# A change to a kernel

A Trainium2 kernel in raw Bass for eight cores. Each change is traced through the code before it is run; then its result is given, and at the end why.

## The inputs

From the reference program:

~~~python
D_MODEL = 1024
BATCH = 1
SEQ = 512
DEPTH = 2
GRID_W = 64
HA = 8
DA = 64
QB = 128
T5_BUCKETS = 32
T5_MAX_DIST = 128
HB = 16
DB = D_MODEL // HB
NA_ROWS = 8
NA_COLS = 16
D_FF = 2816
PLE_DIM = 256
EPS = 1e-6
kernel_name = "hybrid_diffattn_natten_macaron_encoder"
_drawn_inputs = setup_inputs
def setup_inputs(seed: int = 0) -> dict:
    key = jax.random.key(seed)
    ks = jax.random.split(key, 24)
    n_a = (DEPTH + 1) // 2
    n_b = DEPTH // 2
    f32 = jnp.float32
    nrm = lambda k, shape, s: (jax.random.normal(k, shape, f32) * s)
    return {
        "x": nrm(ks[0], (BATCH, SEQ, D_MODEL), 1.0),
        "p": nrm(ks[1], (DEPTH, BATCH, SEQ, PLE_DIM), 1.0),
        "norm_gains": 1.0 + nrm(ks[2], (DEPTH, 4, D_MODEL), 0.02),
        "w_ffn_in": nrm(ks[3], (DEPTH, 2, D_MODEL, 2 * D_FF), D_MODEL ** -0.5),
        "w_ffn_out": nrm(ks[4], (DEPTH, 2, D_FF, D_MODEL), D_FF ** -0.5),
        "t5_table": nrm(ks[5], (T5_BUCKETS, HA), 0.1),
        "a_w_qkv": nrm(ks[6], (n_a, D_MODEL, 3 * D_MODEL), D_MODEL ** -0.5),
        "a_w_o": nrm(ks[7], (n_a, HA * 2 * DA, D_MODEL), D_MODEL ** -0.5),
        "a_q_gain": 1.0 + nrm(ks[8], (n_a, DA), 0.02),
        "a_k_gain": 1.0 + nrm(ks[9], (n_a, DA), 0.02),
        "a_lambda": nrm(ks[10], (n_a, 4, DA), 0.1),
        "a_subln_gain": 1.0 + nrm(ks[11], (n_a, 2 * DA), 0.02),
        "b_w_qkv": nrm(ks[12], (n_b, D_MODEL, 3 * D_MODEL), D_MODEL ** -0.5),
        "b_w_o": nrm(ks[13], (n_b, HB * DB, D_MODEL), D_MODEL ** -0.5),
        "b_q_gain": 1.0 + nrm(ks[14], (n_b, DB), 0.02),
        "b_k_gain": 1.0 + nrm(ks[15], (n_b, DB), 0.02),
        "b_rpb": nrm(ks[16], (n_b, HB, 2 * NA_ROWS - 1, 2 * NA_COLS - 1), 0.1),
        "w_ple_gate": nrm(ks[17], (DEPTH, D_MODEL, D_MODEL), D_MODEL ** -0.5),
        "b_ple_gate": nrm(ks[18], (DEPTH, D_MODEL), 0.01),
        "w_ple_proj": nrm(ks[19], (DEPTH, PLE_DIM, D_MODEL), PLE_DIM ** -0.5),
    }
def setup_inputs(seed=0):
    import zlib
    import numpy as np
    out = dict(_drawn_inputs(seed))
    spreads = {}
    factors = {'a_q_gain': 5.059,
     'a_k_gain': 4.429,
     'a_subln_gain': 4.496,
     'b_q_gain': 8.0,
     'b_k_gain': 8.0,
     'b_rpb': 20.034,
     'b_ple_gate': 38.0}
    for name, (base, spread) in spreads.items():
        noise = np.random.default_rng([zlib.crc32(name.encode()), seed]).standard_normal(out[name].shape)
        drawn = base * np.exp(spread * noise) if base else spread * noise
        out[name] = __import__('jax').numpy.asarray(drawn.astype(out[name].dtype))
    for name, factor in factors.items():
        out[name] = (out[name] * factor).astype(out[name].dtype)
    return out
~~~

## The kernel

This version passes the check below. Parts that the changes do not touch are left out, as marked.

~~~python
import math
from contextlib import ExitStack
import numpy as np
import concourse.bass as bass
from concourse import mybir
F32 = mybir.dt.float32
F32R = mybir.dt.float32r
ALU = mybir.AluOpType
ACT = mybir.ActivationFunctionType
CORES = 8
P = 128
D = 1024
S = 512
# ... lines 14 to 16 left out
GRID_W = 64
ROWS = S // GRID_W
# ... lines 19 to 24 left out
DT = D // P
FT = FF // P
PT = PLE // P
MASKED = -1e30
LAMBDA_INIT = 0.8 - 0.6 * math.exp(0.0)
OWN_C = GRID_W // CORES
LEFT_C = NA_COLS // 2
WIN_C = LEFT_C + OWN_C + NA_COLS // 2 - 1
W = ROWS * WIN_C
O = ROWS * OWN_C
# ... lines 35 to 40 stand in the diff
KQ = S + W
FULL, WIN, OWN = "full", "win", "own"
MODE_IN = [FULL, WIN, WIN]
WIDTH = {FULL: S, WIN: W}
MODE_NORM = [FULL, FULL, WIN, WIN, WIN, WIN]
SLOT = DT * P
RING, RING_WIN, SPARE = 4, 8, 7
LO_AHEAD, LO_AHEAD_GATE = 5, 4
IN2_FIRST = 6
# ... lines 50 to 53 left out
STEP = 256
# ... lines 55 to 57 left out
def _stage(key, sizes, raw):
    FIRST[key] = len(CHUNKS)
    for n in sizes:
        CHUNKS.append((n, raw))
for _l in range(2):
    for _j in range(2):
# ... lines 64 to 68 left out
        else:
            _stage(("out", _f), [b - a for a, b in zip(OUT_CUTS, OUT_CUTS[1:])] * DT, _raw)
# ... lines 71 to 76 left out
N_CHUNKS = len(CHUNKS)
# ... lines 78 to 88 left out
HI_COUNT = {}
for _n in range(N_SPLIT):
    if not CHUNKS[_n][1]:
        HI_COUNT[_n] = len(HI_COUNT) + 1
# ... lines 93 to 108 left out
PLACE, RAW_BEFORE, HI_BEFORE, TURN = [], [], [], []
_last, _turns = {}, {}
for _n in range(N_CHUNKS):
# ... lines 112 to 115 left out
    PLACE.append(_at)
# ... lines 117 to 142 left out
def trunk(nc, ins, out):
    base = (nc.sbuf_base + 31) // 32 * 32
    with ExitStack() as ctx:
        def sem(name):
            return ctx.enter_context(nc.semaphore(name))
        cursor = [base]
        def place(name, shape, dt, at=None):
            cur = cursor if at is None else at
            t = nc.alloc_sbuf_tensor_at(name, shape, dt, offset=cur[0])
            cur[0] += -(-int(np.prod(shape[1:])) * 4 // 32) * 32
            return t
        w_buf = []
        w_raw = []
        def triple(i, cur):
            at = [(cursor if cur is None else cur)[0] + SLOT * 4]
            w_raw.append([place(f"w_raw{i}_{part}", (P, SLOT), F32, at) for part in (1, 2)])
            w_buf.append([place(f"w_raw{i}", (P, SLOT), F32, cur),
                          place(f"w_hi{i}", (P, SLOT), F32R, cur),
                          place(f"w_lo{i}", (P, SLOT), F32R, cur)])
        for i in range(RING):
# ... lines 163 to 169 stand in the diff
        lam = place("lam", (P, 8), F32)
        pace = place("pace", (P, 1), F32)
        row_max = place("row_max", (P, 2, 2), F32)
        neg_max = place("neg_max", (P, 2, 2), F32)
        row_sum = place("row_sum", (P, 2, 2), F32)
        inv_sum = place("inv_sum", (P, 2, 2), F32)
        inv_tok = place("inv_tok", (P, 4), F32)
        own_sums = place("own_sums", (P, 2), F32)
        own_root = place("own_root", (P, 2), F32)
        own_y2 = place("own_y2", (P, 2), F32)
        own_inv = place("own_inv", (P, 2), F32)
        inv_rms = place("inv_rms", (P, S), F32)
# ... lines 182 to 189 stand in the diff
            triple(i, extra)
        assert extra[0] == cursor[0]
        shared = cursor[0]
        c = [shared]
        act_hi = place("act_hi", (P, FT, S), F32R, c)
        act_lo = place("act_lo", (P, FT, S), F32R, c)
        tail = c[0]
        g_full = [place(f"g_full{i}", (P, S), F32, c) for i in range(2)]
        u_full = [place(f"u_full{i}", (P, S), F32, c) for i in range(2)]
# ... lines 199 to 201 left out
        lam_in = place("lam_in", (P, 4 * DH), F32, [shared + (2 * FT - 1) * S * 4])
        c = [shared]
        v_a = place("v_a", (P, 4, D), F32, c)
        o_a = place("o_a", (P, DT, W), F32, c)
        c = [shared + max(c[0] - shared, FT * W2 * 4 + (DT * W + DT * W2) * 4)]
# ... lines 207 to 209 left out
        k_hi = place("k_hi", (P, S), F32R, c)
        k_lo = place("k_lo", (P, S), F32R, c)
        q_hi = place("q_hi", (P, W), F32R, c)
        q_lo = place("q_lo", (P, W), F32R, c)
        s_a = [place(f"s_a{i}", (P, 2, S), F32, c) for i in range(2)]
# ... lines 215 to 218 left out
        c = [shared + (4 * D + DT * W2) * 4]
        bias_a = [place(f"bias_a{i}", (P, S), F32, c) for i in range(2)]
        assert c[0] <= shared + (FT * W2 + DT * W + DT * W2) * 4
        c = [shared]
        act_w = place("act_w", (P, FT, W2), F32R, c)
        c_own = [shared]
# ... lines 225 to 227 left out
        w_spare = [place(f"w_spare{i}", (P, SLOT), F32, c_own) for i in range(SPARE - 2)]
# ... lines 229 to 236 left out
        w_spare += [place(f"w_spare{i}", (P, SLOT), F32, own_at) for i in range(SPARE - 2, SPARE)]
# ... lines 238 to 255 left out
        q_sum = place("q_sum", (P, DT), F32, c)
        q_y2 = place("q_y2", (P, DT), F32, c)
        s_b = [place(f"s_b{i}", (P, FAST), F32, c) for i in range(2)]
        at_b = [place(f"at_b{i}", (P, 2, P), F32, c) for i in range(2)]
        o_b = place("o_b", (P, DT, P), F32, c)
        h_t = place("h_t", (P, HALF), F32, c)
        x_o = place("x_o", (P, DT, O), F32, c)
        p_o = place("p_o", (P, PT, O), F32, c)
        ends.append(c[0])
        assert max(ends) <= nc.sbuf_usable_end, (max(ends), nc.sbuf_usable_end)
# ... lines 266 to 273 stand in the diff
        w_in = {(i, part): sem(f"w_in{i}_{part}") for i in range(RING_WIN) for part in range(3)}
        w_in.update({("spare", i): sem(f"w_in_spare{i}") for i in range(SPARE)})
        own_consts_in = sem("own_consts_in")
        eps_set = sem("eps_set")
        warm_set = sem("warm_set")
        gains_scaled = sem("gains_scaled")
        lam_step = sem("lam_step")
        lam_exp = sem("lam_exp")
        v_half_done = sem("v_half_done")
        pads_set = sem("pads_set")
        hi_ready = sem("hi_ready")
        lo_pool = sem("lo_pool")
        lo_dve = sem("lo_dve")
# ... lines 287 to 337 left out
        for l in range(2):
# ... lines 339 to 345 left out
            X.append({n: sem(f"{n}_{'AB'[l]}") for n in names})
        def window(t):
            return t.rearrange("p (r c) -> p r c", c=GRID_W)[:, :, 0:WIN_C]
        def rows(t, cols):
            return t.rearrange("p (r c) -> p r c", c=cols)
# ... lines 351 to 354 left out
        def split_wait(eng, n):
            eng.wait_ge(lo_dve if n in BY_DVE else lo_pool, LO_COUNT[n])
        def raw_of(n):
            i, part = PLACE[n]
            if i == "spare":
                return w_spare[part][:]
            return w_buf[i][0][:] if part == 0 else w_raw[i][part - 1][:]
        class Ahead:
            hi = 0
            lo = 0
        def split_hi(act, upto):
            while Ahead.hi <= min(upto, N_SPLIT - 1):
                n = Ahead.hi
                Ahead.hi += 1
                if CHUNKS[n][1]:
                    continue
                i, size = PLACE[n][0], CHUNKS[n][0] * P
                act.wait_ge(w_in[PLACE[n]], 16 * TURN[n])
                if HI_BEFORE[n] is not None:
                    act.wait_ge(chunk_done, HI_BEFORE[n] + 1)
                act.copy(w_buf[i][1][:, 0:size], w_buf[i][0][:, 0:size]).then_inc(hi_ready, 1)
        def low(eng, n, done):
            i, size = PLACE[n][0], CHUNKS[n][0] * P
            eng.wait_ge(hi_ready, HI_COUNT[n])
# ... lines 379 to 384 stand in the diff
                Ahead.lo += 1
                if n in BY_DVE and not CHUNKS[n][1]:
                    low(dve, n, lo_dve)
        def ahead_of(n):
            if n < N_WIN - RING:
                return n + RING
            if N_WIN <= n < N_WIN + 3:
                return n + LO_AHEAD
            return n + RING_WIN - 1
        def weights_wait(pe, n):
            if CHUNKS[n][1]:
                pe.wait_ge(w_in[PLACE[n]], 16 * TURN[n])
            else:
                split_wait(pe, n)
        def block(pe, mode, bank, n, b, x, first, last):
            i = PLACE[n][0]
            cols = slice(b * P, (b + 1) * P)
            hi, lo = w_buf[i][1][:, cols], w_buf[i][2][:, cols]
            if mode == WIN:
                pe.matmul(ps[:, bank, 0:W2], hi, x[:, 0:W2], start=first, stop=False)
                return pe.matmul(ps[:, bank, 0:W], lo, x[:, 0:W], start=False, stop=last)
            block_high(pe, bank, n, b, x, first)
            return block_low(pe, bank, n, b, x, last)
        def block_high(pe, bank, n, b, x, first):
            hi = w_buf[PLACE[n][0]][1][:, b * P:(b + 1) * P]
            pe.matmul(ps[:, bank, :], hi, x[0], start=first, stop=False)
            pe.matmul(ps[:, bank, :], hi, x[1], start=False, stop=False)
        def block_low(pe, bank, n, b, x, last):
            lo = w_buf[PLACE[n][0]][2][:, b * P:(b + 1) * P]
            return pe.matmul(ps[:, bank, :], lo, x[0], start=False, stop=last)
        def side_copy(act, key, src):
# ... lines 416 to 422 left out
            act.copy(dst, src).then_inc(side_ready, 1)
# ... lines 424 to 445 left out
        def norm_act_high(act, nu, m):
            gain = gains[:, nu * DT + m:nu * DT + m + 1]
# ... lines 448 to 473 left out
        def norm_dve_low(dve, nu, m):
            n = nu * DT + m
            gain, src = gains[:, n:n + 1], h_of(nu)[:, m, :]
            hi, lo = x_parts(nu, m)
            dve.wait_ge(xh_ready, n + 1)
            dve.scalar_tensor_tensor(out=lo, in0=src, scalar=gain, in1=hi.bitcast(F32),
                                     op0=ALU.mult, op1=ALU.subtract).then_inc(xl_ready, 1)
            if nu == 1:
                dve.wait_ge(xwh_ready, m + 1)
                dve.scalar_tensor_tensor(out=rows(xw_a[:, m, W:W2], WIN_C), in0=window(src),
                                         scalar=gain,
                                         in1=rows(xw_a[:, m, 0:W].bitcast(F32), WIN_C),
                                         op0=ALU.mult, op1=ALU.subtract).then_inc(xwl_ready, 1)
# ... lines 487 to 509 left out
            dve.tensor_tensor(inv_rms[:, 0:n], a, b, ALU.mult).then_inc(inv_ready, 1)
            dve.wait_ge(inv_ready, 3 * nu + 3)
        def sum_bank(nu):
            return B_SUM_ATTN if nu in (1, 5) else B_SUM
        def norm_pe(pe, nu):
            n = WIDTH[MODE_NORM[nu]]
            if nu == 0:
                pe.wait_ge(consts_in, CONSTS)
            pe.wait_ge(sq_added, DT * (nu + 1))
            pe.matmul(ps[:, sum_bank(nu), 0:n], ones, sum_sq[:, 0:n], start=True, stop=True
# ... lines 520 to 526 stand in the diff
            if MODE_IN[f] == FULL:
                return act_hi[:, k, :], act_lo[:, k, :]
            return act_w[:, k, :]
        def act_parts(f, i):
            if MODE_IN[f] == FULL:
                return act_hi[:, i, :], act_lo[:, i, :]
            return act_w[:, i, 0:W], act_w[:, i, W:W2]
        def ffn_in_pe(pe, f):
            n0, nu, mode = FIRST["in", f], NU_IN[f], MODE_IN[f]
            def products(u, k0, k1):
                bank = (B_G, B_U)[u % 2] + u // 2 % 2
                for k in range(k0, k1):
# ... lines 539 to 542 left out
            elif IN_EARLY[f]:
                for k in range(DT - 1):
                    x_wait(pe, nu, k)
                    for u in IN_EARLY[f]:
                        if k == 0:
                            weights_wait(pe, n0 + u)
# ... lines 549 to 551 left out
                            elif bank in WO_BANK:
                                pe.wait_ge(h_new, H0["wo", 0] + WO_BANK.index(bank) + 1)
                        products(u, k, k + 1)
            x_wait(pe, nu, DT - 1)
            for u in range(2 if f == 0 else 0, 2 * FT):
                if u in IN_EARLY[f]:
                    mm = products(u, DT - 1, DT)
                elif f == 0 and u == 2:
                    weights_wait(pe, n0 + u)
# ... lines 561 to 563 left out
                else:
                    weights_wait(pe, n0 + u)
                    if u >= 4:
                        pe.wait_ge(scaled, f * 2 * FT + u - 3)
                    mm = products(u, 0, DT)
                mm.then_inc(chunk_done, 1)
                if f > 0 and u == 1:
                    norm_pe(pe, nu)
        def warm_pe(pe):
            pe.wait_ge(warm_set, 1)
            for _ in range(WARM):
                pe.matmul(ps[:, B_WARM, 0:P], inv_rms[:, 0:P], inv_rms[:, 0:P], start=True,
                          stop=True)
# ... lines 577 to 597 stand in the diff
        def ffn_in_act(act, f):
            n0, nu, mode = FIRST["in", f], NU_IN[f], MODE_IN[f]
            g_buf, u_buf = ffn_buffers(f)
            split_hi(act, n0 + (RING if f <= 1 else IN2_FIRST) - 1)
            norm_act_end(act, nu)
            act.preload_act_table_set("silu_and_others")
            def high(p):
                act.wait_ge(prod_ready, f * FT + p + 1)
                act.copy(act_parts(f, p)[0], u_buf[p % 2][:]).then_inc(act_hi_ready, 1)
            for p in range(FT):
                s, pair = p % 2, f * FT + p
                for part, bank in ((0, B_G + s), (1, B_U + s)):
# ... lines 610 to 613 left out
                    if part == 1 and p > 0:
                        high(p - 1)
                    split_hi(act, ahead_of(n0 + u))
                act.wait_ge(scaled, 2 * pair + 1)
                act.activation(g_buf[s][:], g_buf[s][:], ACT.Silu).then_inc(silu_ready, 1)
            high(FT - 1)
        def ffn_in_dve(dve, f):
# ... lines 621 to 623 left out
            if mode == WIN:
                split_lo(dve, n0 + RING - 1)
# ... lines 626 to 635 left out
            def rest(p):
                hi, lo = act_parts(f, p)
                dve.wait_ge(act_hi_ready, f * FT + p + 1)
                dve.tensor_tensor(lo, u_buf[p % 2][:], hi.bitcast(F32), ALU.subtract
                                  ).then_inc(act_lo_ready, 1)
            for p in range(FT):
# ... lines 642 to 644 left out
                for part, buf, bank in ((0, g_buf, B_G + s), (1, u_buf, B_U + s)):
# ... lines 646 to 655 left out
                    split_lo(dve, n0 + u + LO_AHEAD)
# ... lines 657 to 671 left out
        def lambda_dve(dve):
            dve.wait_ge(lam_exp, 1)
            dve.tensor_tensor(lam[:, 4:5], lam[:, 2:3], lam[:, 3:4], ALU.subtract
# ... lines 675 to 679 left out
        def ffn_out_pe(pe, f):
            n0, mode = FIRST["out", f], MODE_IN[f]
            for m in range(DT):
                for q in range(4):
                    n = n0 + 4 * m + q
                    weights_wait(pe, n)
# ... lines 686 to 697 left out
        def ffn_out_act(act, f):
            n0, nu, mode = FIRST["out", f], NU_IN[f] + 1, MODE_IN[f]
            for m in range(DT):
                n = n0 + 4 * m
                for q in range(4):
                    split_hi(act, ahead_of(n + q) - 2)
# ... lines 704 to 708 left out
                if f == 1 and m == DT // 2:
                    act.wait_ge(p_in[0], 16)
                    act.copy(pw[:, :, 0:W], p_raw[:]).then_inc(p_hi_ready, 1)
# ... lines 712 to 728 left out
        def ffn_out_dve(dve, f):
            n0, nu = FIRST["out", f], NU_IN[f] + 1
            for m in range(DT):
                split_lo(dve, n0 + 4 * m + RING_WIN - 3)
                residual_dve(dve, "out", f, m, B_OUT + m % 2, 0.5)
                norm_dve(dve, nu, m)
                if f == 1 and m == DT // 2:
                    dve.wait_ge(p_hi_ready, 1)
                    dve.tensor_tensor(pw[:, :, W:W2], p_raw[:], pw[:, :, 0:W].bitcast(F32),
                                      ALU.subtract).then_inc(p_lo_ready, 1)
        def gate_pe(pe):
            n0, nu = FIRST["proj", 0], 3
            pe.wait_ge(p_lo_ready, 1)
            for m in range(DT):
                n = n0 + m // 4
                if m % 4 == 0:
                    weights_wait(pe, n)
# ... lines 746 to 752 left out
            for m in range(DT):
                weights_wait(pe, n0 + m)
# ... lines 755 to 763 left out
        def gate_act(act):
            n0, nu = FIRST["gate", 0], 3
            for m in range(DT):
# ... lines 767 to 771 left out
                split_hi(act, n0 + 3 + m // 2)
# ... lines 773 to 777 left out
            for m in range(DT + 2):
# ... lines 779 to 788 left out
                if m < DT:
                    split_hi(act, ahead_of(n0 + m))
        def gate_dve(dve):
# ... lines 792 to 794 left out
            split_lo(dve, n0 + LO_AHEAD_GATE - 1)
# ... lines 796 to 803 left out
            for m in range(DT + 2):
# ... lines 805 to 816 left out
                split_lo(dve, n0 + m + LO_AHEAD_GATE)
        def wo_part(pe, m, k0, k1):
            w = raw_of(N_WO + m)
            if k0 == 0:
                weights_wait(pe, N_WO + m)
            for k in range(k0, k1):
# ... lines 823 to 832 left out
        def wo_pe(pe):
# ... lines 834 to 845 left out
            for m in range(WO_EARLY + 2, DT):
                before = WO_BANK.index(WO_BANK[m])
# ... lines 848 to 850 left out
        def wo_act(act):
            nu = 2
            for m in range(DT):
                act.wait_ge(h_new, H0["wo", 0] + m + 1)
                norm_act(act, nu, m)
                split_hi(act, N_WIN + min(m, RING))
        def wo_dve(dve):
            for m in range(DT + 1):
# ... lines 859 to 862 left out
                if m >= 2:
                    split_lo(dve, N_WIN + min(m - 1, RING))
        def kq_pe(pe, t, which):
            n0, x = KQV[0, "kq", t], X[0]
            n = n0 + which
            weights_wait(pe, n)
# ... lines 869 to 885 left out
        def v_sums(part, j):
            width = V_PARTS[0][part][1]
            at = j % 2 * width if width < S else 0
            return ps[:, V_BANKS[part][j], at:at + width]
        def v_cols(part):
            a, width = V_PARTS[0][part]
            return slice(a, a + width)
        def v_done(l, part):
            return KQV[l, "v", part] + V_PARTS[l][part][1] // P
        def values_pe(pe, part, tiles, done=True):
            n0, width = KQV[0, "v", part], V_PARTS[0][part][1]
            per = SLOT // width
            chunks = range(DT // per)
            def products(c, j):
                _, hi, lo = w_buf[PLACE[n0 + c][0]]
                for kk in range(per):
# ... lines 902 to 904 left out
                    cols = slice(kk * width, (kk + 1) * width)
                    dst = v_sums(part, j)
                    pe.matmul(dst, a, hi[:, cols], start=k == 0, stop=False)
                    pe.matmul(dst, b, hi[:, cols], start=False, stop=False)
                    mm = pe.matmul(dst, a, lo[:, cols], start=False, stop=k == DT - 1)
                return mm
            if width == S:
                for c in chunks:
                    weights_wait(pe, n0 + c)
                    for j in tiles:
# ... lines 915 to 917 left out
            for j in tiles:
                for c in chunks:
                    weights_wait(pe, n0 + c)
                    mm = products(c, j)
                    if done and j == tiles[-1]:
# ... lines 923 to 925 left out
        INV_COLS = ([slice(j * P, (j + 1) * P) for j in range(4)],
                    [slice(0, P), slice(P, P + O), slice(P - O, P + O)])
        def turn_inv_pe(pe, l):
            pe.wait_ge(inv_ready, 3 * (4 * l + 1) + 3)
            for j, cols in enumerate(INV_COLS[l]):
                mm = pe.transpose(ps[0:cols.stop - cols.start, 2, j * P:(j + 1) * P],
                                  inv_rms[:, cols], ident)
# ... lines 933 to 963 left out
        K_WIDTH = (S, W)
        def head_sums_pe(pe, l, t):
            x, (_, sq, _) = X[l], qk_of(l, t)
# ... lines 967 to 971 left out
            if l == 0:
                pe.matmul(ps[:, 2, :], head_ones, sq[:, 0:S], start=True, stop=True)
                mm = pe.matmul(ps[:, 3, 0:W], head_ones, sq[:, S:KQ], start=True, stop=True)
# ... lines 975 to 977 left out
        def head_sums_of(l):
            return ps_flat[:, 2 * S:2 * S + (KQ, W)[l]]
        def head_square_act(act, l, t):
            x, (qk, sq, _) = X[l], qk_of(l, t)
            act.wait_ge(x["taken"], (2, 1)[l] * (t + 1))
            act.activation(sq[:], qk[:], ACT.Square).then_inc(x["head_sq"], 1)
        def head_rsqrt_act(act, l, t):
            x, (_, sq, y2) = X[l], qk_of(l, t)
# ... lines 986 to 992 left out
        def head_newton_dve(dve, l, t):
            x, (_, sq, y2) = X[l], qk_of(l, t)
# ... lines 995 to 1001 left out
        def take_a_dve(dve, t, which):
            x, n = X[0], KQV[0, "kq", t]
            if which == 0:
# ... lines 1005 to 1007 left out
                dve.tensor_tensor(qk_a[t % 2][:, 0:S], ps[:, 0, :], inv_rms[:], ALU.mult
                                  ).then_inc(x["taken"], 1)
            else:
                q = qk_a[t % 2][:, S:KQ]
# ... lines 1012 to 1017 left out
        def head_gains_a_dve(dve, t):
            x, (qk, sq, _) = X[0], qk_of(0, t)
            for cols, g in ((slice(0, S), 1), (slice(S, KQ), 0)):
                dve.scalar_tensor_tensor(out=qk[:, cols], in0=qk[:, cols],
                                         scalar=head_gains[:, g:g + 1], in1=sq[:, cols],
                                         op0=ALU.mult, op1=ALU.mult).then_inc(x["qk_normed"], 1)
        def qk_high_act(act, t):
            x = X[0]
            act.wait_ge(x["qk_normed"], 2 * t + 2)
            act.copy(k_hi[:], qk_a[t % 2][:, 0:S]).then_inc(x["qk_hi_ready"], 1)
            act.copy(q_hi[:], qk_a[t % 2][:, S:KQ]).then_inc(x["qk_hi_ready"], 1)
        def qk_low_dve(dve, t):
            x = X[0]
            dve.wait_ge(x["qk_hi_ready"], 2 * t + 2)
            dve.tensor_tensor(k_lo[:], qk_a[t % 2][:, 0:S], k_hi[:].bitcast(F32), ALU.subtract
                              ).then_inc(x["qk_lo_ready"], 1)
            dve.tensor_tensor(q_lo[:], qk_a[t % 2][:, S:KQ], q_hi[:].bitcast(F32), ALU.subtract
                              ).then_inc(x["qk_lo_ready"], 1)
        def scores_a_pe(pe, t, i):
# ... lines 1037 to 1045 left out
            cols = slice(i * QT, (i + 1) * QT)
            for n, (q, k) in enumerate(((q_hi, k_hi), (q_hi, k_lo), (q_lo, k_hi))):
                for c in range(2):
                    part = slice(c * DH, (c + 1) * DH)
                    mm = pe.matmul(ps[0:QT, 4 + 2 * i + c, :], q[part, cols], k[part, :],
# ... lines 1051 to 1066 left out
        def load_bias_a(eng, t, i):
            eng.dma_start(bias_a[i][0:QTP, :], ins["bias_a"][t, i]).then_inc(bias_a_in[i], 16)
# ... lines 1069 to 1077 left out
        def weigh_a_dve(dve, t, i):
# ... lines 1079 to 1086 left out
            dve.scalar_tensor_tensor(out=buf[0:QT, 0, :], in0=buf[0:QT, 0, :],
                                     scalar=inv_sum[0:QT, i, 0:1], in1=buf[0:QT, 1, :],
                                     op0=ALU.mult, op1=ALU.subtract).then_inc(x["a_ready"], 1)
# ... lines 1090 to 1096 left out
        def turned_a_act(act, t, i):
            x = X[0]
            act.wait_ge(x["t_done"], 2 * t + i + 1)
            act.copy(at_a[:, :, i * QT:(i + 1) * QT],
# ... lines 1101 to 1109 left out
        def output_a_act(act, t):
# ... lines 1111 to 1114 left out
            act.copy(o_raw[:], ps[:, 5, 0:W]).then_inc(x["o_copied"], 1)
# ... lines 1116 to 1175 left out
        def attention_a_act(act):
# ... lines 1177 to 1179 left out
            split_hi(act, n0 + 2)
# ... lines 1181 to 1183 left out
            split_hi(act, n0 + 3)
            side_q_act(act, 0)
            head_square_act(act, 0, 0)
            for n in range(KQV[0, "v", 0], v_done(0, 0)):
                split_hi(act, n + 2)
            values_act(act, 0)
            head_rsqrt_act(act, 0, 0)
            split_hi(act, KQV[0, "kq", 1] + 3)
# ... lines 1192 to 1194 left out
            for n in range(KQV[0, "v", 1], v_done(0, 1)):
                split_hi(act, n + 2)
            values_act(act, 1)
            for t in range(DT):
                split_hi(act, min(kq_ahead(t), N_WO - 1))
# ... lines 1200 to 1215 left out
                split_hi(act, min(kq_ahead(t) + 1, N_WO - 1) if t + 1 < DT else N_WIN)
                output_a_act(act, t)
            o_rsqrt_act(act, DT - 1)
        def attention_a_dve(dve):
# ... lines 1220 to 1250 left out
            split_lo(dve, N_WIN)
# ... lines 1252 to 1255 left out
        def key_b_pe(pe, t):
            n, x = KQV[1, "k", t], X[1]
            weights_wait(pe, n)
# ... lines 1259 to 1262 left out
            w = raw_of(n)
# ... lines 1264 to 1271 left out
        def values_proj_b_pe(pe, part):
            n0, (first, second) = KQV[1, "v", part], V_BANKS_B[part]
            for c in range(DT // 2):
                weights_wait(pe, n0 + c)
                for kk in range(2):
                    k, w = 2 * c + kk, raw_of(n0 + c)[:, kk * HALF:(kk + 1) * HALF]
# ... lines 1278 to 1283 left out
        def queries_b_pe(pe):
            pe.wait_ge(own_x_ready, DT)
            for k in range(DT):
                n = KQV[1, "q", 0] + k
                weights_wait(pe, n)
# ... lines 1289 to 1349 left out
        def head_gains_b_dve(dve, t):
            x, (kr, sq, _) = X[1], qk_of(1, t)
# ... lines 1352 to 1354 left out
        def scores_b_pe(pe, t):
# ... lines 1356 to 1361 left out
            for c in range(2):
                part = slice(c * DH, (c + 1) * DH)
# ... lines 1364 to 1399 left out
        def turned_b_act(act, t):
            x, b = X[1], t % 2
            act.wait_ge(x["t_done"], t + 1)
            act.copy(at_b[b][:], ps[:, 6 + b, 0:2 * P].rearrange("p (k q) -> p k q", k=2)
                     ).then_inc(x["at_ready"], 1)
        def values_b_pe(pe, t):
# ... lines 1406 to 1409 left out
            half, pair = divmod(t, 4)
            part = slice(pair // 2 * O, (pair // 2 + 1) * O)
            pe.matmul(ps[:, 3, b * P:(b + 1) * P], v_b[:, t * P:(t + 1) * P], at_b[b][:, 0, :],
                      start=True, stop=False)
            pe.matmul(ps[:, 3, b * P:(b + 1) * P], v_b2[part, half, pair % 2 * P:(pair % 2 + 1) * P],
                      at_b[b][part, 1, :], start=False, stop=True).then_inc(x["pv_done"], 1)
        def output_b_act(act, t):
            x, b = X[1], t % 2
            act.wait_ge(x["pv_done"], t + 1)
            for c in range(2):
                part = slice(c * DH, (c + 1) * DH)
                act.copy(o_b[part, t, 0:O], ps[part, 3, b * P + c * O:b * P + (c + 1) * O]
# ... lines 1422 to 1486 left out
        def own_block(pe, n, at, bank, width, x, first, last):
            for half in range(2):
                a = at + half * width
                mm = pe.matmul(ps[half * O:(half + 1) * O, bank, 0:width], x,
                               raw_of(n)[:, a:a + width], start=first, stop=last)
# ... lines 1492 to 1505 left out
        def own_norm_dve(dve, i):
            dve.wait_ge(ht_turned, i + 1)
            turned = ps[:, T_TURN, :].rearrange("p (j h t) -> p h j t", h=2, t=O)
            gain = gains[:, (6 + i) * DT:(7 + i) * DT].rearrange("p (h j o) -> p h j o", h=2, o=1)
# ... lines 1510 to 1542 left out
        def own_wo_pe(pe, k):
# ... lines 1544 to 1547 left out
            weights_wait(pe, n)
            own_block(pe, n, 0, T_WO, HALF, o_b[:, k, 0:O], k == 0, k == DT - 1
                      ).then_inc(chunk_done, 1)
        def own_residual_pe(pe):
            pe.wait_ge(h_own_ready, 1)
            for m in range(DT):
                half, j = divmod(m, DT // 2)
                pe.matmul(ps[half * O:(half + 1) * O, T_WO, j * P:(j + 1) * P], h_own[:, m, :],
                          ident, start=False, stop=False)
        def own_pe(pe):
# ... lines 1558 to 1562 left out
            for s, (_, n) in enumerate(STEPS):
# ... lines 1564 to 1566 left out
                for k in range(DT):
# ... lines 1568 to 1570 left out
                    if k % per == 0:
                        weights_wait(pe, c)
# ... lines 1573 to 1581 left out
            for n in range(FT):
                tile, half = divmod(n, 2)
                if n == DT:
                    own_act_turn_pe(pe, len(STEPS) - 1)
                weights_wait(pe, n0 + n)
                pe.wait_ge(own_act_ready, tile * P // STEP + 1)
                own_block(pe, n0 + n, 0, T_OUT, HALF, act_o[:, tile, half * O:(half + 1) * O],
# ... lines 1589 to 1591 left out
            for e in range(PT):
                weights_wait(pe, n0 + e)
# ... lines 1594 to 1599 left out
            for k in range(DT):
                weights_wait(pe, n0 + k)
                own_block(pe, n0 + k, 0, T_GATE, HALF, x_o[:, k, :], k == 0, k == DT - 1
                          ).then_inc(chunk_done, 1)
        def own_act(act):
            act.wait_ge(chunk_done, FIRST["wo", 1] + DT)
            act.copy(h_t[:], ps[:, T_WO, :]).then_inc(ht_ready, 1)
# ... lines 1607 to 1609 left out
            def turned(s):
                n = STEPS[s][1]
                act.wait_ge(own_act_turned, s + 1)
                act.copy(act_o[:, STEP // P * s:STEP // P * s + n // P, :],
                         ps[:, T_ACT[s % 2], 0:n].rearrange("p (e q) -> p e q", q=P)
                         ).then_inc(own_act_ready, 1)
            for s, (_, n) in enumerate(STEPS):
# ... lines 1617 to 1628 left out
        def own_dve(dve):
            own_norm_dve(dve, 0)
            for s, (_, n) in enumerate(STEPS):
# ... lines 1632 to 1643 left out
            halves = [slice(part * STEP, (part + 1) * STEP) for part in range(2)]
            for part, cols in enumerate(halves):
                dve.scalar_tensor_tensor(out=g_own[part][:], in0=ps[:, T_GATE, cols],
                                         scalar=own_inv[:, 1:2], in1=gate_row[:, cols],
                                         op0=ALU.mult, op1=ALU.add).then_inc(own_z, 1)
            for part, cols in enumerate(halves):
                dve.wait_ge(own_sig, part + 1)
                dve.tensor_tensor(act_t[part][:], g_own[part][:], ps[:, T_PROJ, cols], ALU.mult
                                  ).then_inc(own_t, 1)
                dve.wait_ge(own_t, part + 1)
                dve.tensor_tensor(h_t[:, cols], h_t[:, cols], act_t[part][:], ALU.add
                                  ).then_inc(own_out, 1)
# ... lines 1656 to 1676 stand in the diff
            act.wait_ge(consts_in, CONSTS)
            ffn_in_act(act, 0)
            ffn_out_act(act, 0)
            attention_a_act(act)
            wo_act(act)
            ffn_in_act(act, 1)
            ffn_out_act(act, 1)
            gate_act(act)
            ffn_in_act(act, 2)
# ... lines 1686 to 1689 left out
        def _(sp):
            def stream(n):
                size, before = CHUNKS[n][0] * P, RAW_BEFORE[n]
                if n == N_WO + RING:
                    sp.wait_ge(chunk_done, N_WO)
                if n == N_WIN + RING + 2:
                    sp.wait_ge(chunk_done, N_WIN)
                    sp.wait_ge(h_new, H0["wo", 0] + DT)
                if PLACE[n][0] == "spare" and TURN[n] == 1:
                    sp.wait_ge(chunk_done, N_ATTN)
                    sp.wait_ge(h_new, H0["out", 2] + DT)
                elif before is not None and not CHUNKS[before][1] and PLACE[n][1] == 0:
                    split_wait(sp, before)
                elif before is not None:
# ... lines 1704 to 1713 stand in the diff
            sp.dma_start(gate_bias[:], ins["gate_bias"]).then_inc(consts_in, 16)
            sp.dma_start(head_gains[:, 0:5], ins["head_gains"]).then_inc(consts_in, 16)
            sp.dma_start(lam_in[:], ins["lam"].to_broadcast((P, 4 * DH))).then_inc(consts_in, 16)
            for n in range(RING, N_CHUNKS):
                stream(n)
                if n == N_WIN + RING_WIN:
                    sp.dma_start(p_raw[:], ins["p_0"]).then_inc(p_in[0], 16)
                    sp.dma_start(p_o[:], ins["p_1"]).then_inc(p_in[1], 16)
                if n == FIRST["out", 2] + RING_WIN:
                    sp.wait_ge(chunk_done, FIRST["out", 2])
                    sp.dma_start(bias_b[:], ins["bias_b"]).then_inc(bias_b_in, 16)
                    sp.dma_start(pair_ones[:], ins["pairs"]).then_inc(own_consts_in, 16)
                    for half in range(2):
                        sp.dma_start(gate_row[half * O:(half + 1) * O, :],
                                     ins["gate_row"][half:half + 1, :].to_broadcast((O, HALF))
                                     ).then_inc(own_consts_in, 16)
            for part in range(2):
                cols = slice(part * STEP, (part + 1) * STEP)
                sp.wait_ge(own_out, part + 1)
                sp.dma_start(out[:, cols], h_t[:, cols]).then_inc(out_stored, 16)
            sp.wait_ge(out_stored, 32)
        @blk.gpsimd
        def _(pool):
# ... lines 1737 to 1741 left out
            for b in range(2):
                pool.memset(s_b[b][:], 0.0)
            pool.wait_ge(chunk_done, FIRST["in", 2])
            pool.memset(x_f[:, :, W:XF], 0.0).then_inc(pads_set, 1)
            pool.wait_ge(h_new, H0["out", 2] + DT)
            pool.tensor_copy(h_own[:].rearrange("p m (r c) -> p m r c", c=OWN_C),
                             h_w[:].rearrange("p m (r c) -> p m r c", c=WIN_C)
                             [:, :, :, LEFT_C:LEFT_C + OWN_C]).then_inc(h_own_ready, 1)
        @blk.vector
# ... lines 1751 to 1764 stand in the diff
                    split_lo(dve, 2)
            split_lo(dve, 3)
            ffn_in_dve(dve, 0)
            ffn_out_dve(dve, 0)
            attention_a_dve(dve)
            wo_dve(dve)
            ffn_in_dve(dve, 1)
            ffn_out_dve(dve, 1)
            gate_dve(dve)
# ... lines 1774 to 1778 left out
        def _(pe):
# ... lines 1780 to 1795 left out
def token_order(core):
    tokens = np.arange(S)
# ... lines 1798 to 1800 left out
def t5_bucket(rel):
    half = T5_BUCKETS // 2
    exact = half // 2
    n = np.abs(rel)
    large = exact + (np.log(np.maximum(n, 1).astype(np.float32) / exact)
                     / np.float32(math.log(T5_MAX_DIST / exact)) * (half - exact)).astype(np.int32)
    return np.where(rel > 0, half, 0) + np.where(n < exact, n, np.minimum(large, half - 1))
def position_bias(table, core):
    order = token_order(core)
    queries = order.reshape(ROWS, GRID_W)[:, 0:WIN_C].reshape(2, QT)
    bucket = t5_bucket(order[None, None, :] - queries[:, :, None])
    bias = np.zeros((HA, 2, QTP, S), np.float32)
    bias[:, :, 0:QT] = table[bucket].transpose(3, 0, 1, 2)
    return bias
def neighbourhood_bias(rpb, core):
    bias = np.full((HB, ROWS, OWN_C, ROWS, WIN_C), MASKED, np.float32)
    for j in range(OWN_C):
        for r in range(ROWS):
# ... lines 1819 to 1822 left out
            if core == MIRRORED:
                end = GRID_W - start - first_column(core)
                bias[:, ROWS - 1 - r, OWN_C - 1 - j, :, end - NA_COLS:end] = part[:, ::-1, ::-1]
# ... lines 1826 to 1828 left out
    return np.ascontiguousarray(bias.reshape(DT, 2 * O, W).transpose(1, 0, 2))
def kernel(x, p, norm_gains, w_ffn_in, w_ffn_out, t5_table, a_w_qkv, a_w_o, a_q_gain, a_k_gain,
# ... lines 1831 to 1834 left out
    def arr(a):
        return np.ascontiguousarray(np.asarray(a))
    def tiles(a, n):
        return arr(a.reshape(n, P, -1).transpose(1, 0, 2))
    def out_tiles(w, kt):
        mt = w.shape[1] // P
        return w.reshape(kt, P, mt, P).transpose(2, 1, 0, 3).reshape(mt, P, kt * P)
    stream = np.zeros((N_CHUNKS, P, SLOT), np.float32)
    def put(n, blocks):
        stream[n, :, 0:blocks.shape[1]] = blocks
    for l in range(2):
        for j in range(2):
# ... lines 1847 to 1849 left out
            w = np.asarray(w_ffn_in)[l, j].reshape(DT, P, 2, FT, P).transpose(3, 2, 1, 0, 4)
            for n, blocks in enumerate(w.reshape(2 * FT, P, DT * P)):
                put(FIRST["in", f] + n, blocks)
            for m, blocks in enumerate(out_tiles(np.asarray(w_ffn_out)[l, j], FT)):
# ... lines 1854 to 1856 left out
        qkv = np.asarray((a_w_qkv, b_w_qkv)[l])[0]
# ... lines 1858 to 1865 left out
        v = qkv[:, 2 * D:].reshape(DT, P, D)
        for part, (a, width) in enumerate(V_PARTS[l]):
            per = SLOT // width
            cols = v[:, :, a:a + width].reshape(DT // per, per, P, width).transpose(0, 2, 1, 3)
            for c, blocks in enumerate(cols):
                put(KQV[l, "v", part] + c, blocks.reshape(P, SLOT))
        if l == 1:
            continue
        for m, blocks in enumerate(out_tiles(np.asarray(a_w_o)[0], DT)):
            put(FIRST["wo", l] + m, blocks)
        proj = out_tiles(np.asarray(w_ple_proj)[l], PT)
        for n in range(2):
            put(FIRST["proj", l] + n, np.concatenate(list(proj[4 * n:4 * n + 4]), 1))
        for m, blocks in enumerate(out_tiles(np.asarray(w_ple_gate)[l], DT)):
            put(FIRST["gate", l] + m, blocks)
    for key, w in (("wo", b_w_o[0]), ("proj", w_ple_proj[1]), ("gate", w_ple_gate[1])):
        for k, rows_ in enumerate(np.asarray(w).reshape(-1, P, D)):
            put(FIRST[key, 1] + k, rows_)
    w = np.asarray(w_ffn_in)[1, 1].reshape(DT, P, 2, 2, HID)
    for i, (a, n) in enumerate(STEPS):
        cols = w[..., a:a + n].transpose(0, 1, 3, 2, 4).reshape(DT, P, 4 * n)
        per = STEP // n
        for c, blocks in enumerate(cols.reshape(DT // per, per, P, 4 * n).transpose(0, 2, 1, 3)):
            put(FIRST["in", 3] + DT * i + c, blocks.reshape(P, SLOT))
    w = np.asarray(w_ffn_out)[1, 1].reshape(2, OWN_TILES, P, D).transpose(1, 0, 2, 3)
# ... lines 1891 to 1897 stand in the diff
             for g in (a_q_gain, a_k_gain, b_q_gain, b_k_gain)]
    shared["head_gains"] = arr(np.stack(twice + [np.asarray(a_subln_gain)[0]], 1))
    shared["lam"] = arr(np.asarray(a_lambda)[0].reshape(1, 4 * DH))
    eye = np.eye(P, dtype=np.float32)
    pairs = np.kron(np.ones((2, 2), np.float32), np.eye(O, dtype=np.float32))
    heads = np.kron(np.eye(2, dtype=np.float32), np.ones((DH, DH), np.float32))
    shared["consts"] = arr(np.concatenate([eye, np.ones((P, P), np.float32), heads], 1))
    shared["pairs"] = arr(pairs)
    maps = []
    for core in range(CORES):
        order = token_order(core)
        def rolled(a):
# ... lines 1910 to 1916 stand in the diff
        own_p["bias_a"] = position_bias(np.asarray(t5_table), core)
        maps.append({f"in_{name}": a for name, a in {**shared, **own_p}.items()})
    nc = bacc.Bacc("TRN2", target_bir_lowering=False, num_devices=1)
    ins = {}
    for name, a in maps[0].items():
        ins[name[3:]] = nc.dram_tensor(name, a.shape, mybir.dt.from_np(a.dtype),
                                       kind="ExternalInput").ap()
    out = nc.dram_tensor("out_dram", (P, HALF), F32, kind="ExternalOutput").ap()
    trunk(nc, ins, out)
    r = run_bass_kernel_spmd(nc, maps, core_ids=list(range(CORES)))
    got = np.stack([r.results[core]["out_dram"] for core in range(CORES)])
    got = got.reshape(CORES, 2, ROWS, OWN_C, HALF)
    got[MIRRORED] = got[MIRRORED, :, ::-1, ::-1].copy()
    return arr(got.transpose(2, 0, 3, 1, 4)).reshape(1, S, D)
~~~

## The check

Each version is built for the chip and then run in the instruction-level simulator with its race detector on. The run must end, and the outputs must be finite and agree with the reference within bounds. A version can fail by a data race, a semaphore race, a deadlock, NaN or inf, wrong values, a read of memory that it has not written, or a refusal by the build. The simulator fills memory that was never written with NaN and refuses most reads of bytes that still belong to an earlier tile.

## Change 1, to the kernel above

~~~diff
--- before.py
+++ after.py
@@ -35,6 +35,7 @@
 W2 = 2 * W
 FAST = 256
 XF = 3 * O
+X_PIECES = ((0, 1), (1, 2), (2, 4), (4, 6), (6, 8))
 ROWS_T = ROWS // 2
 QT = ROWS_T * WIN_C
 QTP = 96
@@ -163,7 +164,6 @@
             triple(i, None)
         consts = place("consts", (P, 3 * P), F32)
         ident, ones, head_ones = (consts[:, i * P:(i + 1) * P] for i in range(3))
-        gains = place("gains", (P, 8 * DT), F32)
         gate_bias = place("gate_bias", (P, DT), F32)
         head_gains = place("head_gains", (P, 8), F32)
         eps = place("eps", (P, 2), F32)
@@ -182,8 +182,10 @@
         sum_sq = place("sum_sq", (P, S), F32)
         square = [place(f"square{i}", (P, S), F32) for i in range(2)]
         side = [place(f"side{i}", (P, W), F32) for i in range(N_SIDE)]
-        extra = [cursor[0]]
-        h = place("h", (P, DT, S), F32)
+        extra = [cursor[0] + 8 * DT * 4]
+        gains_x = place("gains_x", (P, 8 * DT + DT * S), F32)
+        gains = gains_x[:, 0:8 * DT]
+        h = gains_x[:, 8 * DT:].rearrange("p (m s) -> p m s", s=S)
         x_hi = place("x_hi", (P, DT, S), F32R)
         x_lo = place("x_lo", (P, DT, S), F32R)
         for i in range(RING, RING_WIN):
@@ -266,8 +268,10 @@
         ps = ctx.enter_context(nc.psum_tensor("ps", [P, 8, S], F32))
         ps_flat = ps[:].rearrange("p b s -> p (b s)")
         consts_in = sem("consts_in")
-        gains_in = sem("gains_in")
-        x_in = [sem(f"x_in{m}") for m in range(DT // 2)]
+        x_in = [sem(f"x_in{i}") for i in range(len(X_PIECES))]
+        early_in = [sem(f"early_in{u}") for u in range(2)]
+        hi_half = sem("hi_half")
+        lo_half = sem("lo_half")
         p_in = [sem(f"p_in{i}") for i in range(2)]
         bias_a_in = [sem(f"bias_a_in{i}") for i in range(2)]
         bias_b_in = sem("bias_b_in")
@@ -379,6 +383,30 @@
             eng.tensor_tensor(w_buf[i][2][:, 0:size], w_buf[i][0][:, 0:size],
                               w_buf[i][1][:, 0:size].bitcast(F32), ALU.subtract
                               ).then_inc(done, 1)
+        def x_landed(eng, m):
+            i = [a for a, _ in X_PIECES].index(m) if m in [a for a, _ in X_PIECES] else None
+            if i is not None:
+                eng.wait_ge(x_in[i], 16)
+        EARLY = (slice(0, SLOT // 2), slice(SLOT // 2, SLOT))
+        def early_hi(act, u, half):
+            raw, hi, _ = w_buf[PLACE[u][0]]
+            if half == 0:
+                act.wait_ge(early_in[u], 16)
+            else:
+                act.wait_ge(w_in[PLACE[u]], 16)
+                Ahead.hi = u + 1
+            act.copy(hi[:, EARLY[half]], raw[:, EARLY[half]]
+                     ).then_inc(hi_ready if half else hi_half, 1)
+        def early_lo(dve, u, half):
+            raw, hi, lo = w_buf[PLACE[u][0]]
+            if half == 0:
+                dve.wait_ge(hi_half, u + 1)
+            else:
+                dve.wait_ge(hi_ready, HI_COUNT[u])
+                Ahead.lo = u + 1
+            cols = EARLY[half]
+            dve.tensor_tensor(lo[:, cols], raw[:, cols], hi[:, cols].bitcast(F32), ALU.subtract
+                              ).then_inc(lo_dve if half else lo_half, 1)
         def split_lo(dve, upto):
             while Ahead.lo <= min(upto, N_SPLIT - 1):
                 n = Ahead.lo
@@ -520,7 +548,7 @@
                       ).then_inc(sq_summed, 1)
         NU_IN = [0, 2, 4]
         IN_EARLY = [(), (0, 2, 1), (0, 2, 1)]
-        WARM, B_WARM = 14, 7
+        WARM, B_WARM = 20, 7
         def ffn_buffers(f):
             return (g_full, u_full) if MODE_IN[f] == FULL else (g_win, u_win)
         def act_of(f, k):
@@ -577,21 +605,32 @@
         def first_two_pe(pe):
             n0, nu, banks = FIRST["in", 0], 0, (B_G, B_U)
             def high(u, k0, k1):
-                pe.wait_ge(hi_ready, HI_COUNT[n0 + u])
+                if k0 < DT // 2:
+                    pe.wait_ge(hi_half, u + 1)
+                else:
+                    pe.wait_ge(hi_ready, HI_COUNT[n0 + u])
                 for k in range(k0, k1):
                     x_wait(pe, nu, k)
                     block_high(pe, banks[u], n0 + u, k, x_of(nu, k), k == 0)
             def lows(u, k0, k1):
-                weights_wait(pe, n0 + u)
+                if k0 < DT // 2:
+                    pe.wait_ge(lo_half, u + 1)
+                else:
+                    weights_wait(pe, n0 + u)
                 for k in range(k0, k1):
                     mm = block_low(pe, banks[u], n0 + u, k, x_of(nu, k), k == DT - 1)
                 return mm
-            high(0, 0, 4)
-            lows(0, 0, 4)
-            high(0, 4, 6)
-            high(1, 0, 6)
-            lows(0, 4, 6)
-            lows(1, 0, 6)
+            high(0, 0, 1)
+            lows(0, 0, 1)
+            high(0, 1, 2)
+            high(1, 0, 2)
+            lows(0, 1, 2)
+            lows(1, 0, 2)
+            for a, b in ((2, 4), (4, 6)):
+                high(0, a, b)
+                high(1, a, b)
+                lows(0, a, b)
+                lows(1, a, b)
             for u in range(2):
                 high(u, 6, DT)
                 lows(u, 6, DT).then_inc(chunk_done, 1)
@@ -1656,21 +1695,20 @@
         blk = ctx.enter_context(nc.Block())
         @blk.scalar
         def _(act):
-            act.dma_start(gains[:], ins["gains"]).then_inc(gains_in, 16)
-            for m in range(0, DT, 2):
-                act.dma_start(h[:, m:m + 2, :], ins["x"][:, m:m + 2, :]).then_inc(x_in[m // 2], 16)
+            act.dma_start(gains_x[:, 0:8 * DT + S], ins["x"][:, 0:8 * DT + S]).then_inc(x_in[0], 16)
+            for (m, end), landed in zip(X_PIECES[1:], x_in[1:]):
+                act.dma_start(h[:, m:end, :], ins["x"][:, 8 * DT + m * S:8 * DT + end * S]
+                              .rearrange("p (m s) -> p m s", s=S)).then_inc(landed, 16)
             act.preload_act_table_set("natural_log_exp_and_others")
-            act.wait_ge(gains_in, 16)
+            halves = {0: (0, 0), 1: (1, 0), 3: (0, 1), 5: (1, 1)}
             for m in range(DT):
-                act.wait_ge(x_in[m // 2], 16)
+                x_landed(act, m)
                 norm_act_high(act, 0, m)
-                if m == 0:
-                    split_hi(act, 0)
-                if m == 5:
-                    split_hi(act, 1)
+                if m in halves:
+                    early_hi(act, *halves[m])
             for m in range(DT):
                 norm_act_square(act, 0, m)
-                if m == 1:
+                if m == 0:
                     split_hi(act, 2)
             split_hi(act, 3)
             act.wait_ge(eps_set, 1)
@@ -1704,10 +1742,15 @@
                     sp.wait_ge(chunk_done, before + 1)
                 sp.dma_start(raw_of(n)[:, 0:size], ins["w"][n, :, 0:size]
                              ).then_inc(w_in[PLACE[n]], 16)
-            stream(0)
-            sp.wait_ge(x_in[0], 16)
-            stream(1)
-            sp.wait_ge(x_in[DT // 2 - 1], 16)
+            def early(u, half):
+                sp.dma_start(raw_of(u)[:, EARLY[half]], ins["w"][u, :, EARLY[half]]
+                             ).then_inc(w_in[PLACE[u]] if half else early_in[u], 16)
+            early(0, 0)
+            early(1, 0)
+            sp.wait_ge(x_in[1], 16)
+            early(0, 1)
+            early(1, 1)
+            sp.wait_ge(x_in[3], 16)
             stream(2)
             stream(3)
             sp.dma_start(consts[:], ins["consts"]).then_inc(consts_in, 16)
@@ -1751,14 +1794,12 @@
         def _(dve):
             dve.memset(eps[:], EPS).then_inc(eps_set, 1)
             dve.memset(inv_rms[:, 0:P], 0.0).then_inc(warm_set, 1)
-            dve.wait_ge(gains_in, 16)
+            halves = {0: (0, 0), 1: (1, 0), 3: (0, 1), 5: (1, 1)}
             for m in range(DT):
-                dve.wait_ge(x_in[m // 2], 16)
+                x_landed(dve, m)
                 norm_dve_low(dve, 0, m)
-                if m == 1:
-                    split_lo(dve, 0)
-                if m == 5:
-                    split_lo(dve, 1)
+                if m in halves:
+                    early_lo(dve, *halves[m])
             for m in range(DT):
                 norm_dve_add(dve, 0, m)
                 if m == 0:
@@ -1891,7 +1932,7 @@
     for n, rows_ in enumerate(w.reshape(FT, P, D)):
         put(FIRST["out", 3] + n, rows_)
     shared = {"w": stream}
-    shared["gains"] = arr(np.asarray(norm_gains).reshape(8 * DT, P).T)
+    gains = np.asarray(norm_gains).reshape(8 * DT, P).T
     shared["gate_bias"] = arr(np.asarray(b_ple_gate)[0].reshape(DT, P).T)
     shared["gate_row"] = arr(np.asarray(b_ple_gate)[1].reshape(2, HALF))
     twice = [np.concatenate([np.asarray(g)[0]] * 2)
@@ -1910,7 +1951,8 @@
             return a[:, order]
         def columns(a, c, n):
             return a.reshape(a.shape[0], ROWS, GRID_W)[:, :, c:c + n].reshape(a.shape[0], -1)
-        own_p = {"x": tiles(rolled(np.asarray(x)[0].T), DT)}
+        x_rows = tiles(rolled(np.asarray(x)[0].T), DT).reshape(P, DT * S)
+        own_p = {"x": arr(np.concatenate([gains, x_rows], 1))}
         own_p["p_0"] = tiles(columns(rolled(np.asarray(p)[0, 0].T), 0, WIN_C), PT)
         own_p["p_1"] = tiles(columns(rolled(np.asarray(p)[1, 0].T), LEFT_C, OWN_C), PT)
         own_p["bias_b"] = neighbourhood_bias(np.asarray(b_rpb)[0], core)
~~~

### Trace

**Step 1, the diff in order.**
- `X_PIECES`: five x ranges, of 1, 1, 2, 2 and 2 tiles.
- SBUF: `gains` (256 bytes) leaves its place and becomes the head of `gains_x`, with `h` as the rest. `extra` starts 256 bytes past the cursor.
- Semaphores: `gains_in` goes. `x_in` grows from 4 to 5. `early_in[0..1]`, `hi_half` and `lo_half` are new.
- Helpers: `x_landed`, `EARLY`, `early_hi` and `early_lo` touch `w_buf` of chunks 0 and 1 in column halves.
- `WARM` goes from 14 to 20 (bank 7).
- `first_two_pe`: new waits and a new order on `B_G` and `B_U`.
- Scalar block: merged gains/x load, halves at m = 0, 1, 3, 5, and `split_hi(act, 2)` after square 0.
- Sync block: four half loads. Vector block: the same half table.
- Host: `gains` is concatenated in front of x.

**Step 2, the layout.** Let c be the cursor at `extra = [cursor[0] + 8 * DT * 4]`, so `extra` is c+256. `gains_x` takes (64 + 4096)·4 = 16640 bytes, a multiple of 32, so `h` occupies c+256 to c+16640. `x_hi` and `x_lo` add 16384 each, so the cursor ends at c+49408. Four triples take 4·3·4096 = 49152 bytes from c+256, which is also c+49408, so `assert extra[0] == cursor[0]` holds. The removed 256 bytes balance the added ones, and `shared` does not move. Do the ring triples 4 to 7 overwrite `gains`, which is still needed by later norms? They begin at c+256 and `gains` ends there, so it survives.

**Step 3, views.** `gains` is `gains_x[:, 0:64]`. Its uses `gains[:, n:n + 1]` and `gains[:, (6 + i) * DT:(7 + i) * DT].rearrange(...)` slice columns of one row. `h` is a `p (m s) -> p m s` view with dim 0 stepping one row, so `h[:, m, :]` names the right 512 floats. The operand stays inside the tensor and keeps its partitions in dim 0.

**Step 4, host and loads.** `ins["x"]` is (128, 4160) float32. Piece 0 copies columns 0:576, which are gains and tile 0. Piece (1,2) reads 64+512 to 64+1024, and piece (6,8) reads 64+3072 to 4160. All tiles are covered once, the pieces after piece 0 with shapes [128, n, 512] on both sides. `shared["gains"]` disappears, and so does its only printed reader.

**Step 5, x before use.** `x_landed` waits at m = 0, 1, 2, 4, 6 on `x_in[0..4]`. At m = 3, 5 and 7 the piece was already waited for at m = 2, 4 and 6, on the same engine. Is the removed `gains_in` wait still needed? `gains` arrives in the same DMA as tile 0, and both ACT and DVE wait for `x_in[0]` at 16 before their first `gains` operand. Each x semaphore belongs to one DMA, so 16 means everything landed.

**Step 6, weight halves on SP and ACT.** SP issues `early(0,0)` and `early(1,0)` at once, incrementing `early_in[0]` and `early_in[1]`. After `x_in[1]` it issues the second halves, incrementing `w_in[PLACE[0]]` and `w_in[PLACE[1]]` by 16, just as a full `stream` did, so the `TURN` arithmetic stays. ACT at m=0 waits `early_in[0]` and raises `hi_half` to 1. At m=1 it raises `hi_half` to 2. At m=3 it waits `w_in` for chunk 0, sets `Ahead.hi = 1` and raises `hi_ready` to 1. At m=5 it does chunk 1, giving `Ahead.hi = 2` and `hi_ready` 2. `split_hi(act, 2)` then starts at n = 2, with no chunk repeated or skipped. A DMA writing raw columns 512:1024 beside a copy reading 0:512 touches disjoint bytes.

**Step 7, DVE halves.** At m=0 it waits `hi_half` 1 and gives `lo_half` 1. At m=1 it waits 2 and gives 2. At m=3 it waits `HI_COUNT[0]` = 1 and raises `lo_dve` to 1. At m=5 it raises `lo_dve` to 2. `Ahead.lo` becomes 2, so `split_lo(dve, 2)` proceeds with chunk 2. This counts correctly if chunks 0 and 1 are in `BY_DVE`. That set is built in left-out lines; the removed `split_lo(dve, 0)` and `split_lo(dve, 1)` placed in this loop are consistent with it, and nothing printed contradicts it.

**Step 8, reuse of raw buffer 0.** The later stream into that place goes through `split_wait(sp, before)`, satisfied by the second low half. Is the first half's reader finished? Both low halves are on VectorE, whose queue the Trainium skill's PSUM page calls strict FIFO. The first low half also waited on `hi_half`, hence on ACT's copy and on the `early_in` DMA. The chain covers all readers and the earlier writer. `hi` and `lo` reuse remains behind `chunk_done`.

**Step 9, PE order.** Blocks 0 to 3 lie in columns 0:512, exactly `EARLY[0]`, and `k0 < DT // 2` picks the half semaphores for them. Chunk 0 highs run 0, then 1, then 2–3, 4–5, 6–7; its lows take the same ranges. Chunk 1 runs 0–1, 2–3, 4–5, 6–7 for both. No range crosses 4, so each wait covers its whole range. Every low of k follows a high of k, which did `x_wait`. `start` appears only on the first k=0 high in each bank, and nothing else clears `B_G` or `B_U` within the groups. The skill states that matmuls start and complete in program order. `stop` comes at low k=7, whose result carries `chunk_done`, once per chunk.

**Step 10, a cycle?** PE's middle trip (4,6) needs `hi_ready` 2 and `lo_dve` 2, which ACT and DVE produce at m=5. ACT's m=5 needs `w_in` of chunk 1, loaded after `x_in[1]`, whose DMA ACT issued before any wait. SP's `x_in[3]` wait likewise depends only on a DMA already issued. DVE needs ACT alone. Some lines of `norm_act_high` are left out. `split_hi(act, 2)` moving before square 1 waits only for `stream(2)`, a DMA behind `x_in[3]`; DVE gets `hi_ready` 3 sooner, so no cycle forms there.

**Step 11, warm-up.** Six further matmuls read the zeroed `inv_rms` into bank 7, after `warm_set`. They precede PE's sum matmul in order, and the later `inv_rms` values derive from that sum, so no write overtakes the reads.

**Step 12, weighing.** No fault follows from the printed lines. The riskiest new access is the reload over raw half 0 of chunk 0, closed by `split_wait(sp, before)` through DVE's in-order queue. What remains uncertain is the left-out membership of chunks 0 and 1 in `BY_DVE` and unseen waits. The forecast is that the version passes.

Verdict before the run: it passes the check (chance of passing: 88 in 100).

### Result

The version passed the check. It also gave the right result on a Trainium2 chip.

## Why change 1 passed

A near version read memory that it had not written, or went out of bounds:

~~~text
RuntimeError: Attempt to read data for sbuf tensor h_93 (id: 50) accessed memory that's potentially conflicting with
  - x_first_91 (line 152, 
~~~

From that version to this one:

~~~diff
--- before.py
+++ after.py
@@ -183,8 +183,8 @@
         square = [place(f"square{i}", (P, S), F32) for i in range(2)]
         side = [place(f"side{i}", (P, W), F32) for i in range(N_SIDE)]
-        x_first = place("x_first", (P, 8 * DT + S), F32, [cursor[0]])
-        gains = place("gains", (P, 8 * DT), F32)
-        extra = [cursor[0]]
-        h = place("h", (P, DT, S), F32)
+        extra = [cursor[0] + 8 * DT * 4]
+        gains_x = place("gains_x", (P, 8 * DT + DT * S), F32)
+        gains = gains_x[:, 0:8 * DT]
+        h = gains_x[:, 8 * DT:].rearrange("p (m s) -> p m s", s=S)
         x_hi = place("x_hi", (P, DT, S), F32R)
         x_lo = place("x_lo", (P, DT, S), F32R)
@@ -1696,5 +1696,5 @@
         @blk.scalar
         def _(act):
-            act.dma_start(x_first[:], ins["x"][:, 0:8 * DT + S]).then_inc(x_in[0], 16)
+            act.dma_start(gains_x[:, 0:8 * DT + S], ins["x"][:, 0:8 * DT + S]).then_inc(x_in[0], 16)
             for (m, end), landed in zip(X_PIECES[1:], x_in[1:]):
                 act.dma_start(h[:, m:end, :], ins["x"][:, 8 * DT + m * S:8 * DT + end * S]
~~~

The easiest place to break was the merged first load, which fills `gains` and tile 0 of `h` in one DMA. It holds because all three names are one tensor: the DMA writes `gains_x[:, 0:8 * DT + S]`, while `gains = gains_x[:, 0:8 * DT]` and `h = gains_x[:, 8 * DT:].rearrange(...)` are views of it. Every later read therefore names bytes that were written under the same tensor.

The near version placed `x_first` at `[cursor[0]]` without advancing the cursor, then placed `gains` and `h` over the same bytes. `x_first` covers (64 + 512)·4 = 2304 bytes: 256 under `gains` and 2048 under tile 0 of `h`. The DMA wrote `x_first[:]`, so the first 2048 bytes of `h` still belonged to `x_first` when `h` was read. The message names exactly this pair, `h_93` against `x_first_91`. The addresses and values would have been the right ones.

The deciding rule is the check's: it refuses most reads of bytes that still belong to an earlier tile. That rule is the simulator's, seen in the message. The near version on a chip: not run.

Visibility is kept as well: `x_landed` waits for `x_in[0]` at 16 on ACT and on DVE, and one DMA alone raises that semaphore.

The trace in hindsight. The forecast was right. Step 3 came closest to the deciding fact by reading `gains` and `h` as views of `gains_x`, but it tested only range and partition step. It never asked under which tensor name the merged DMA writes, and Step 12 ranked the reload of raw half 0 as riskiest instead. Step 5 closed the removed `gains_in` wait correctly. Step 7 rested on left-out lines for the membership of chunks 0 and 1 in `BY_DVE`, and Step 10 left some lines of `norm_act_high` unseen. The passed check settles both for this kernel: the counts are met and no wait hangs.

To carry over. When one DMA is merged to fill what were two buffers, check that its destination and all later readers are views of one tensor. If the bytes were last written through a second tensor placed over them, this simulator refuses most reads of them, even where every address and wait is right. Overlap alone is not the fault: this kernel places other tensors over each other, such as the ring triples 4 to 7 over `h`, `x_hi` and `x_lo`, and passes.
